# A change to a kernel

A Trainium2 kernel in raw Bass. Each change is traced through the code before it is run; then its result is given, and at the end why.

## The inputs

From the reference program:

~~~python
D_MODEL = 1024
BATCH = 1
SEQ = 256
DEPTH = 2
CHUNK = 64
N_HEADS = 16
HEAD_DIM = 64
IDX_HEADS = 8
IDX_DIM = 64
TOPK_MAX = 256
A_QBLOCK = 64
B_QBLOCK = 128
ROPE_THETA = 10000.0
D_FF = 2816
N_EXPERTS = 8
TOP_K = 2
RMS_EPS = 1e-6
kernel_name = "yoco_dsa_fox_moe_trunk"
_drawn_inputs = setup_inputs
def setup_inputs(seed: int = 0) -> dict:
    key = jax.random.key(seed)
    ks = jax.random.split(key, 20)
    n_a = DEPTH // 2
    n_b = DEPTH - n_a
    n_dense = (DEPTH + 1) // 2
    n_moe = DEPTH // 2
    hd = N_HEADS * HEAD_DIM
    a_in_width = 3 * hd + IDX_HEADS * IDX_DIM + IDX_DIM + IDX_HEADS
    out_scale = (2.0 * DEPTH) ** -0.5
    def w(k, shape, fan_in, extra=1.0):
        return jax.random.normal(k, shape, jnp.float32) * (fan_in ** -0.5) * extra
    def gain(k, shape):
        return 1.0 + 0.02 * jax.random.normal(k, shape, jnp.float32)
    return {
        "x": jax.random.normal(ks[0], (BATCH, SEQ, D_MODEL), jnp.float32),
        "a_norm": gain(ks[1], (n_a, D_MODEL)),
        "a_w_in": w(ks[2], (n_a, D_MODEL, a_in_width), D_MODEL),
        "a_w_out": w(ks[3], (n_a, hd, D_MODEL), hd, out_scale),
        "kv_norm": gain(ks[4], (D_MODEL,)),
        "w_kv": w(ks[5], (D_MODEL, 2 * hd + N_HEADS), D_MODEL),
        "b_f": 3.0 + 0.5 * jax.random.normal(ks[6], (N_HEADS,), jnp.float32),
        "b_norm": gain(ks[7], (n_b, D_MODEL)),
        "b_w_q": w(ks[8], (n_b, D_MODEL, hd), D_MODEL),
        "b_w_out": w(ks[9], (n_b, hd, D_MODEL), hd, out_scale),
        "ffn_norm": gain(ks[10], (DEPTH, D_MODEL)),
        "dense_w_gate_up": w(ks[11], (n_dense, D_MODEL, 2 * D_FF), D_MODEL),
        "dense_w_down": w(ks[12], (n_dense, D_FF, D_MODEL), D_FF, out_scale),
        "moe_router": w(ks[13], (n_moe, D_MODEL, N_EXPERTS), D_MODEL),
        "moe_w_gate_up": w(ks[14], (n_moe, N_EXPERTS, D_MODEL, 2 * D_FF), D_MODEL),
        "moe_w_down": w(ks[15], (n_moe, N_EXPERTS, D_FF, D_MODEL), D_FF, out_scale),
        "final_norm": gain(ks[16], (D_MODEL,)),
    }
def setup_inputs(seed=0):
    import zlib
    import numpy as np
    out = dict(_drawn_inputs(seed))
    spreads = {}
    factors = {'kv_norm': 3.601, 'b_norm': 8.0, 'final_norm': 2.862}
    for name, (base, spread) in spreads.items():
        noise = np.random.default_rng([zlib.crc32(name.encode()), seed]).standard_normal(out[name].shape)
        drawn = base * np.exp(spread * noise) if base else spread * noise
        out[name] = __import__('jax').numpy.asarray(drawn.astype(out[name].dtype))
    for name, factor in factors.items():
        out[name] = (out[name] * factor).astype(out[name].dtype)
    return out
~~~

## The kernel

This version passes the check below. Parts that the changes do not touch are left out, as marked.

~~~python
from contextlib import ExitStack
import numpy as np
import concourse.bass as bass
from concourse import mybir
F32 = mybir.dt.float32
F32R = mybir.dt.float32r
I32 = mybir.dt.int32
ALU = mybir.AluOpType
ACT = mybir.ActivationFunctionType
AX_X = mybir.AxisListType.X
P = 128
SEQ = 256
D = 1024
HEADS = 16
HD = 64
IDX_HEADS = 8
F = 2816
EXPERTS = 8
CHUNK = 64
TOPK = 64
EPS = 1e-6
T = SEQ // P
KC = D // P
FB = F // 256
HALF = 512
UNIT = 4 * HALF
A_TAIL = HD + IDX_HEADS
LOG = P + SEQ
BLOCKS = [
    ("tail_a", 0), ("rope_index", 0), ("rope_q", 0), ("rope_q", 1), ("rope_k", 0), ("rope_k", 1), ("v", 0), ("v", 1),
    ("res", 0), ("res", 1),
    ("copy_q", 0), ("copy_q", 1),
    ("copy_k", 0), ("copy_k", 1), ("tail_f", 0), ("v", 0), ("v", 1),
    ("res", 0), ("res", 1),
    ("router", 0),
]
WIDTH = {"tail_a": A_TAIL, "tail_f": HEADS, "router": EXPERTS}
B_A, B_OUT_A, B_Q, B_KV, B_OUT_B, B_ROUTER = range(0, 8), range(8, 10), range(10, 12), range(12, 17), range(17, 19), 19
B_FORGET = B_KV[2]
# ... lines 40 to 45 stand in the diff
    before = sum(1 if BLOCKS[i][0] in WIDTH else 2 for i in range(b))
    return before + (FFN_UNITS if b >= B_Q[0] else 0)
DENSE_U = first_unit(9) + 2
PRE = first_unit(B_ROUTER) + 1
MOE_UNITS = EXPERTS * FFN_UNITS
RING_PRE = 6
RING = 11
SPLIT = 3
TURN_LAG, PV_LAG, OUT_LAG, SPREAD_LAG = 2, 3, 4, 5
STEPS = HEADS + SPREAD_LAG
AHEAD = 3
ROUTE_EXP, ROUTE_CHOSEN, ROUTE_STEPS = 5, 9, 17
ZEROED = 4
NEG = -1e30
TAKEN = -3e38
def unit_words(u):
    for b, (kind, _) in enumerate(BLOCKS):
        if kind in WIDTH and first_unit(b) == u:
            return KC * WIDTH[kind]
    return UNIT
def gate_up_unit(b, half):
    return 3 * b - (1 if b else 0) + half
def down_unit(b, blocks=FB):
    return 3 * b + (4 if b < blocks - 1 else 2)
def expert_unit(n, what, half=0):
    second, n = divmod(n, EXPERTS * FB)
    at = gate_up_unit(n, half) if what == "gate_up" else down_unit(n, EXPERTS * FB)
    return second * MOE_UNITS + at
def dve_part(words):
    return (words * 21 // 32) // 8 * 8
# ... lines 76 to 78 left out
    def by(self, instruction, k=1):
# ... lines 80 to 82 left out
def trunk(nc, x, pre_stream, moe_stream, gain_cols, final_norm, b_f, consts, out):
    with ExitStack() as ctx:
# ... lines 85 to 102 left out
        bf_rows = sb("bf_rows", [P, HEADS])
        small = sb("small", [P, 480])
        flag = sb("flag", [P, 1], I32)
        ps = ctx.enter_context(nc.psum_tensor("ps", [P, 8, HALF], F32))
# ... lines 107 to 127 left out
        upper = cst[:, P:2 * P]
        ones = cst[:, 2 * P:3 * P]
# ... lines 130 to 136 left out
        neg_fT = by_column[0:HEADS // 2, :].rearrange("p (o t) -> p o t", o=2)
        at = [0]
        def part(n):
            at[0] += n
            assert at[0] <= 480
# ... lines 142 to 153 left out
        chosen = full_max[:, 0:16].rearrange("p (t n) -> p t n", t=T)
# ... lines 155 to 158 left out
        r_most = lf[:, 6:7]
# ... lines 160 to 181 left out
        route_step, route_exp, route_cum = sem("route_step"), sem("route_exp"), sem("route_cum")
# ... lines 183 to 210 left out
        def norm_of(b):
            return None if BLOCKS[b][0] == "res" else 0 if b in B_A else 2 if b < B_ROUTER else 3
# ... lines 213 to 230 left out
        def block_ready(eng, b, t):
            if t == 0:
                eng.wait_ge(tile0_done, b + 1)
            else:
                eng.wait_ge(used, units_of(b)[-1] + 1)
        def moe_used(eng, it, m):
            eng.wait_ge(used, it * (2 * FFN_UNITS) + (PRE + m + 1))
        def units_of(b):
            n = 1 if BLOCKS[b][0] in WIDTH else 2
            return range(first_unit(b), first_unit(b) + n)
        block = ctx.enter_context(nc.Block())
        @block.sync
        def _(sp):
# ... lines 244 to 262 left out
            for m in range(RING):
                if m < RING_PRE:
                    split_done(max(v for v in range(PRE) if v % RING_PRE == m) + 1)
                elif m == RING_PRE:
                    sp.wait_ge(pv_done, 2 * HEADS)
# ... lines 268 to 274 left out
            sp.wait_ge(route_step, ROUTE_STEPS)
            with sp.If(sp.value_load(flag[0:1, 0:1], min_val=0, max_val=1) > 0):
# ... lines 277 to 284 left out
        def _(act):
# ... lines 286 to 321 left out
                        nc.scalar.activation(kT[high, 1, 4 * c:4 * c + 4, tok], src[high], ACT.Copy).then_inc(turned_out, 1)
                    elif kind == "copy_q":
                        scale = HD ** -0.5
                        nc.scalar.activation(qT[low, 4 * c:4 * c + 4, tok], src[low], ACT.Copy, scale=scale)
                        nc.scalar.activation(qT_high[high, 4 * c:4 * c + 4, tok], src[high], ACT.Copy,
                                             scale=scale).then_inc(turned_out, 1)
                    else:
                        dst = qiT if kind == "rope_index" else qT
                        scale = HD ** -0.5 if kind.endswith("q") else 1.0
                        nc.scalar.activation(dst[:, 4 * c:4 * c + 4, tok], src, ACT.Copy, scale=scale).then_inc(turned_out, 1)
            def use(u):
                hi(u + AHEAD)
            def after_block(b):
                kind, c = BLOCKS[b]
                if kind in ("v", "copy_k", "copy_q"):
                    act.wait_ge(rstd_made, norm_of(b) + 1)
                if kind == "v":
                    for t in range(T):
                        block_ready(act, b, t)
                        nc.scalar.activation(val[:, t, c * HALF:(c + 1) * HALF], ps[:, bank_of(b, t), :], ACT.Copy,
                                             scale=rstd_of(b, t)).then_inc(evict_act, 1)
                if kind in ("copy_k", "copy_q"):
                    for t in range(T):
                        block_ready(act, b, t)
                        if t == 0 and b - 1 in TURNING:
                            act.wait_ge(block_turned, turn_no(b - 1, T - 1))
                        nc.scalar.activation(stage[:, t, :], ps[:, bank_of(b, t), :], ACT.Copy,
                                             scale=rstd_of(b, t)).then_inc(evict_act, 1)
            def blocks(bs):
# ... lines 351 to 356 stand in the diff
                        n = TAILS.index(b) + 1
                        act.wait_ge(tail_product, n)
                        width = WIDTH[BLOCKS[b][0]]
                        nc.scalar.activation(tailT[0:width, :], ps[0:width, bank_of(b, 0), 0:SEQ], ACT.Copy).then_inc(tail_copied, 1)
                    if s:
# ... lines 362 to 369 stand in the diff
                    if s:
                        spread(s, (2, 3))
# ... lines 372 to 378 stand in the diff
                            act.wait_ge(index_done, i + 1)
                            if i >= 2:
                                act.wait_ge(score_step, 2 * (i - 1))
                            nc.scalar.activation(relu[:, i % 2, :], ps[:, 6 + i % 2, 0:LOG], ACT.Relu).then_inc(relu_done, 1)
            def forget():
                act.wait_ge(f_step, 2)
                nc.scalar.activation(fe[:, :], fa[:, :], ACT.Exp, scale=-1.0).then_inc(f_exp, 1)
                act.wait_ge(f_exp, 1)
                nc.scalar.activation(fl[:, :], fe[:, :], ACT.Ln, bias=1.0).then_inc(f_ln, 1)
            def forget_rows():
                act.wait_ge(f_out, 2)
                act.dma_start(kT[HD:HD + 1, 0, :, :], neg_fT[:, 0, :]).then_inc(f_landed, 16)
                act.dma_start(kT[0:1, 1, :, :], neg_fT[:, 1, :]).then_inc(f_landed, 16)
            def attention(k):
                for n in range(STEPS):
                    if n < HEADS:
                        g = k * HEADS + n
                        act.wait_ge(masked, g + 1)
                        if n >= 2:
                            act.wait_ge(probs_turned, g - 1)
                        for t, cols in ((0, slice(0, P)), (1, slice(P, LOG))):
                            nc.scalar.activation(prob[:, n % 2, cols], logit[:, n % 2, cols], ACT.Exp,
                                                 bias=neg_max[:, 2 * n + t:2 * n + t + 1],
                                                 accum_out=row_sum[:, 2 * n + t:2 * n + t + 1]).then_inc(exp_done, 1)
                    m = n - TURN_LAG
                    if 0 <= m < HEADS:
                        g = k * HEADS + m
                        act.wait_ge(probs_turned, g + 1)
# ... lines 407 to 413 stand in the diff
            spread(0)
            for u in range(AHEAD - 1):
                hi(u)
            act.wait_ge(x_landed, 16)
            norm(0)
            hi(AHEAD - 1)
            blocks(B_A)
            attention(0)
            blocks(B_OUT_A)
            act.wait_ge(rstd_made, 2)
            for b in range(FB + 1):
                if b < FB:
                    use(DENSE_U + gate_up_unit(b, 0))
                if b >= 1:
                    act.wait_ge(hid_turned, b)
                    if b >= 3:
                        act.wait_ge(used, DENSE_U + down_unit(b - 3) + 1)
                    nc.scalar.activation(hid_hi[:, (b - 1) % 2, :, :],
                                         ps[:, 6 + (b - 1) % 2, :].rearrange("p (c n) -> p c n", c=2),
                                         ACT.Copy).then_inc(hid_hi_made, 1)
                if b < FB:
                    use(DENSE_U + gate_up_unit(b, 1))
                    for t in range(T):
                        if t == 0:
                            act.wait_ge(gu_tile0, b + 1)
                        else:
                            act.wait_ge(used, DENSE_U + gate_up_unit(b, 1) + 1)
                        if b >= 1:
                            act.wait_ge(hid_done, T * (b - 1) + t + 1)
                        nc.scalar.activation(silu[:, t, :], ps[:, gate_bank(b, t), 0:256], ACT.Silu,
                                             scale=rstd[:, 2 + t:3 + t]).then_inc(silu_done, 1)
                if 1 <= b < FB - 1:
                    use(DENSE_U + down_unit(b - 1))
            use(DENSE_U + down_unit(FB - 2))
            spread(3)
            use(DENSE_U + down_unit(FB - 1))
            act.wait_ge(added, 4)
            norm(2)
            blocks(B_Q)
            blocks(B_KV)
            attention(1)
            blocks(B_OUT_B)
            blocks([B_ROUTER])
# ... lines 457 to 462 stand in the diff
                act.wait_ge(landed[s], it * (16 * 2 * FFN_UNITS // RING) + 16 * n)
                moe_used(act, it, m - SPLIT)
                nc.scalar.activation(w_hi[:, (PRE + m) % SPLIT, :], raw_at(s, UNIT), ACT.Copy).then_inc(hi_made, 1)
            def tokens_out(it, e, buf):
                for c in range(KC):
                    if c % 4 == 0:
                        act.wait_ge(gathered, it * 4 + (2 * e + c // 4 + 1))
                    nc.scalar.activation(x_hi[:, c, buf * P:(buf + 1) * P],
                                         ps[:, 6 + c // 4, (c % 4) * P:(c % 4 + 1) * P], ACT.Copy,
                                         scale=gains[:, 4 * KC + c:4 * KC + c + 1]).then_inc(token_hi, 1)
            def silu_moe(it, n):
                moe_used(act, it, expert_unit(n, "gate_up", 1))
                act.wait_ge(hid_done, it * (2 * FB) + (T * FB + n - 1))
                nc.scalar.activation(silu[:, n % 2, :], ps[:, 2 + n % 2, 0:256], ACT.Silu).then_inc(silu_done, 1)
            def hid_moe(it, n):
                act.wait_ge(hid_turned, it * (2 * FB) + (FB + n + 1))
                moe_used(act, it, 3 * (n - 2) + 4)
                nc.scalar.activation(hid_hi[:, n % 2, :, 0:P],
                                     ps[:, 4 + n % 2, 0:256].rearrange("p (c n) -> p c n", c=2),
                                     ACT.Copy).then_inc(hid_hi_made, 1)
            def split_behind(it, m, last):
                if not last or m + AHEAD < MOE_UNITS * (m // MOE_UNITS + 1):
                    hi_moe(it, m + AHEAD)
            def expert(it, e, last):
                for b in range(2, FB if last else FB + 2):
                    n = FB * e + b
                    hid_moe(it, n - 1)
                    split_behind(it, expert_unit(n, "gate_up", 0), last)
                    if b == 7 and not last:
# ... lines 492 to 506 left out
            def experts(second):
                e0, n0, m0 = EXPERTS * second, EXPERTS * FB * second, MOE_UNITS * second
                if second:
                    for m in range(m0, m0 + AHEAD):
                        hi_moe(0, m)
                tokens_out(0, e0, 0)
                hi_moe(0, m0 + AHEAD)
                silu_moe(0, n0)
                hi_moe(0, m0 + AHEAD + 1)
                hid_moe(0, n0)
                hi_moe(0, m0 + AHEAD + 2)
                silu_moe(0, n0 + 1)
                hi_moe(0, m0 + AHEAD + 3)
                hi_moe(0, m0 + AHEAD + 4)
# ... lines 521 to 526 left out
            with act.If(act.value_load(flag[0:1, 0:1], min_val=0, max_val=1) > 0):
# ... lines 528 to 531 left out
        def _(dve):
            def lo(u):
                words = words_of(u)
                s, _ = raw_slot(u)
                n = dve_part(words)
                dve.wait_ge(hi_made, u + 1)
                nc.vector.tensor_tensor(w_lo[:, u % SPLIT, 0:n], raw_at(s, n), w_hi[:, u % SPLIT, 0:n].bitcast(F32),
                                        ALU.subtract).then_inc(lo_made_dve, 1)
# ... lines 540 to 550 left out
            def spread(s, rounds=range(KC // 2)):
                for j in rounds:
                    for c in (2 * j, 2 * j + 1):
# ... lines 554 to 557 left out
                        if g is None:
                            ins = nc.vector.tensor_tensor(x_lo[:, c, :], src, hi_part, ALU.subtract)
                        else:
                            ins = nc.vector.scalar_tensor_tensor(x_lo[:, c, :], src, gains[:, g * KC + c:g * KC + c + 1],
# ... lines 562 to 564 left out
            def rope(b):
                kind, _ = BLOCKS[b]
                heads = 1 if kind == "tail_a" else 8
                for t in range(T):
# ... lines 569 to 581 left out
                    for j in range(2):
                        ins = nc.vector.scalar_tensor_tensor(w[:, :, j, :], src[:, :, 1 - j, :], rstd_of(b, t),
# ... lines 584 to 586 left out
            def forget():
                b = B_FORGET
                for t in range(T):
                    block_ready(dve, b, t)
                    nc.vector.scalar_tensor_tensor(fz[:, t, :], ps[:, bank_of(b, t), 0:HEADS], rstd_of(b, t), bf_rows[:, :],
# ... lines 592 to 600 left out
            def forget_out():
                dve.wait_ge(f_cum, 1)
                nc.vector.tensor_copy(f_tok.rearrange("p t n -> p (t n)"), ps[:, 6, 0:2 * HEADS]).then_inc(f_out, 1)
                nc.vector.tensor_scalar(neg_fT, ps[0:HEADS // 2, 7, :].rearrange("c (o t) -> c o t", o=2), -1.0, None, ALU.mult).then_inc(f_out, 1)
# ... lines 605 to 617 left out
                        block_ready(dve, b, t)
                        nc.vector.tensor_scalar(r_in[:, t, 0:EXPERTS], ps[:, bank_of(b, t), 0:EXPERTS], rstd_of(b, t), None,
                                                ALU.mult).then_inc(evict_dve, 1)
            scores = Count(score_step)
            spans = ((slice(0, P), slice(0, P)), (slice(P, LOG), slice(2 * P, LOG)))
            def add_scores():
                for i in range(IDX_HEADS):
                    dve.wait_ge(relu_done, i + 1)
                    if i:
                        dve.wait_ge(score_step, scores.n)
                    for t, (cols, _) in enumerate(spans):
                        if i == 0:
                            scores.by(nc.vector.tensor_scalar(score[:, cols], relu[:, 0, cols], wi[:, t, 0:1], None, ALU.mult))
                        else:
                            scores.by(nc.vector.scalar_tensor_tensor(score[:, cols], relu[:, i % 2, cols], wi[:, t, i:i + 1],
                                                                     score[:, cols], ALU.mult, ALU.add))
                dve.wait_ge(score_step, scores.n)
                for t, (_, own) in enumerate(spans):
                    scores.by(nc.vector.tensor_tensor(score[:, own], score[:, own], chunk_mask, ALU.add))
                dve.wait_ge(score_step, scores.n)
            def choose_keys():
                for t, (cols, _) in enumerate(spans):
                    scores.by(nc.vector.max(top8[:, t, :], score[:, cols]))
                dve.wait_ge(score_step, scores.n)
                for t, (cols, _) in enumerate(spans):
                    scores.by(nc.vector.match_replace(score[:, cols], top8[:, t, :], score[:, cols], TAKEN))
                dve.wait_ge(score_step, scores.n)
            rounds = [0]
            def blocks(bs):
# ... lines 647 to 660 stand in the diff
                        choose_keys()
                        rounds[0] += 1
                    if b == 6:
                        assert rounds[0] * 8 == TOPK
                        nc.vector.tensor_scalar(masks[:, :], score[:, :], TAKEN / 2, NEG, ALU.is_gt, ALU.mult).then_inc(mask_made, 1)
                    after_block(b)
                    if s:
# ... lines 668 to 674 stand in the diff
                    if n < HEADS:
                        g = k * HEADS + n
                        dve.wait_ge(logits_done, g + 1)
                        if n >= 2:
                            dve.wait_ge(exp_done, 2 * (g - 1))
                        for t, cols in ((0, slice(0, P)), (1, slice(P, LOG))):
                            src, dst = ps[:, n % 2, cols], logit[:, n % 2, cols]
                            add = (masks if k == 0 else causal)[:, cols]
                            steps.by(nc.vector.tensor_tensor_reduce(dst, src, add, 1.0, TAKEN, ALU.add, ALU.max,
                                                                    row_max[:, 2 * n + t:2 * n + t + 1]))
                        dve.wait_ge(max_step, steps.n)
                        two = slice(2 * n, 2 * n + 2)
                        if k == 0:
                            nc.vector.tensor_scalar(neg_max[:, two], row_max[:, two], -1.0, None, ALU.mult).then_inc(masked, 1)
                        else:
                            steps.by(nc.vector.tensor_tensor(full_max[:, two], row_max[:, two], f_tok[:, :, n], ALU.add))
                            dve.wait_ge(max_step, steps.n)
                            nc.vector.tensor_tensor(neg_max[:, two], f_tok[:, :, n], full_max[:, two], ALU.subtract).then_inc(masked, 1)
                    m = n - OUT_LAG
                    if 0 <= m < HEADS:
                        g = k * HEADS + m
                        two = slice(2 * m, 2 * m + 2)
                        dve.wait_ge(exp_done, 2 * (g + 1))
                        nc.vector.reciprocal(row_inv[:, two], row_sum[:, two]).then_inc(inv_made, 1)
                        dve.wait_ge(inv_made, g + 1)
                        dve.wait_ge(pv_done, g + 1)
# ... lines 701 to 707 stand in the diff
            steps = Count(max_step)
            dve.wait_ge(small_landed, 32)
            spread(0)
            for u in range(AHEAD - 1):
                lo(u)
            norm(0)
            lo(AHEAD - 1)
            dve.wait_ge(consts_landed, 16)
            blocks(B_A)
            dve.wait_ge(mask_made, 1)
            attention(0)
            blocks(B_OUT_A)
            for b in range(FB + 1):
                if b < FB:
                    lo(DENSE_U + gate_up_unit(b, 0) + AHEAD)
                if b >= 1:
                    dve.wait_ge(hid_hi_made, b)
                    nc.vector.tensor_tensor(hid_lo[:, (b - 1) % 2, :, :],
                                            ps[:, 6 + (b - 1) % 2, :].rearrange("p (c n) -> p c n", c=2),
                                            hid_hi[:, (b - 1) % 2, :, :].bitcast(F32), ALU.subtract).then_inc(hid_lo_made, 1)
                if b < FB:
                    lo(DENSE_U + gate_up_unit(b, 1) + AHEAD)
                    for t in range(T):
                        dve.wait_ge(silu_done, T * b + t + 1)
                        if b >= 1 and t == 0:
                            dve.wait_ge(hid_turned, b)
                        nc.vector.scalar_tensor_tensor(hid[:, t, :], ps[:, gate_bank(b, t), 256:512], rstd[:, 2 + t:3 + t], silu[:, t, :],
                                                       ALU.mult, ALU.mult).then_inc(hid_done, 1)
                if 1 <= b < FB - 1:
                    lo(DENSE_U + down_unit(b - 1) + AHEAD)
            lo(DENSE_U + down_unit(FB - 2) + AHEAD)
# ... lines 739 to 747 left out
            lo(DENSE_U + down_unit(FB - 1) + AHEAD)
# ... lines 749 to 751 left out
            dve.wait_ge(f_out, 2)
            attention(1)
            blocks(B_OUT_B)
            route = Count(route_step)
            def link(ins):
                route.by(ins)
                dve.wait_ge(route_step, route.n)
            nc.vector.memset(r_in[:, :, EXPERTS:14], TAKEN).then_inc(route_step, 1)
            nc.vector.memset(r_rep[:, :, :], TAKEN).then_inc(route_step, 1)
            route.n = 2
            blocks([B_ROUTER])
            dve.wait_ge(evict_dve, n_dve)
            dve.wait_ge(route_step, 2)
            for t in range(T):
                route.by(nc.vector.max(r_top[:, t, :], r_in[:, t, :]))
            dve.wait_ge(route_step, route.n)
            link(nc.vector.tensor_scalar(r_neg, r_top[:, :, 0], -1.0, None, ALU.mult))
            assert route.n == ROUTE_EXP
            link(nc.vector.tensor_copy(r_rep[:, :, 0:2], r_top[:, :, 0:2]))
            for t in range(T):
                route.by(nc.vector.match_replace(r_out[:, t, :], r_rep[:, t, :], r_in[:, t, :], -TAKEN))
            dve.wait_ge(route_step, route.n)
            link(nc.vector.tensor_scalar(chosen, r_out[:, :, 0:EXPERTS], -TAKEN / 2, None, ALU.is_gt))
            assert route.n == ROUTE_CHOSEN
            dve.wait_ge(route_exp, 2)
            link(nc.vector.tensor_tensor(gate, r_exp, chosen, ALU.mult))
            link(nc.vector.tensor_reduce(r_den, gate, AX_X, ALU.add))
            link(nc.vector.reciprocal(r_inv, r_den))
            for t in range(T):
                route.by(nc.vector.tensor_scalar(gate[:, t, :], gate[:, t, :], r_inv[:, t:t + 1], None, ALU.mult))
# ... lines 782 to 790 stand in the diff
                i = (PRE + m) % SPLIT
                dve.wait_ge(hi_made, it * 66 + (PRE + m + 1))
                nc.vector.tensor_tensor(w_lo[:, i, 0:n], raw_at(s, n), w_hi[:, i, 0:n].bitcast(F32),
                                        ALU.subtract).then_inc(lo_made_dve, 1)
            def column(table, t, it, e):
                e = e % EXPERTS
                if isinstance(it, int):
                    return table[:, t, e + 2 * it:e + 2 * it + 1]
                return table[:, t, bass.ds(it * 2 + e, 1)]
            def pick_tokens(it, e):
                dve.wait_ge(gathered, it * 4 + 2 * e)
                for t in range(T):
                    ins = nc.vector.tensor_scalar(pick[:, t, :], iota1, column(slot, t, it, e), column(chosen, t, it, e),
                                                  ALU.is_equal, ALU.mult)
                    ins.then_inc(pick_made, 1)
            def pick_gates(it, e):
                dve.wait_ge(block_turned, it * 2 + (TURNED + e))
                for t in range(T):
                    ins = nc.vector.tensor_scalar(pick_gate[:, t, :], iota1, column(slot, t, it, e), column(gate, t, it, e),
                                                  ALU.is_equal, ALU.mult)
                    ins.then_inc(gate_picked, 1)
            def tokens_out(it, e, buf):
                for c in range(KC):
                    dve.wait_ge(token_hi, it * (2 * KC) + (KC * e + 4 * (c // 4 + 1)))
                    nc.vector.scalar_tensor_tensor(x_lo[:, c, buf * P:(buf + 1) * P],
                                                   ps[:, 6 + c // 4, (c % 4) * P:(c % 4 + 1) * P],
                                                   gains[:, 4 * KC + c:4 * KC + c + 1],
                                                   x_hi[:, c, buf * P:(buf + 1) * P].bitcast(F32),
                                                   ALU.mult, ALU.subtract).then_inc(token_lo, 1)
            def hid_moe(it, n):
# ... lines 821 to 828 left out
            def split_behind(it, m, last):
                if not last or m + AHEAD < MOE_UNITS * (m // MOE_UNITS + 1):
                    lo_moe(it, m + AHEAD)
            def expert(it, e, last):
                for b in range(2, FB if last else FB + 2):
                    n = FB * e + b
                    hid_lo_moe(it, n - 1)
                    if b == FB + 1:
                        add_experts(it, e)
                    split_behind(it, expert_unit(n, "gate_up", 0), last)
                    if b == 4 and not last:
                        pick_tokens(it, e + 1)
                    if b == 5:
                        pick_gates(it, e)
                    if b == 7 and not last:
                        tokens_out(it, e + 1, (e + 1) % 2)
                    hid_moe(it, n)
                    split_behind(it, expert_unit(n, "gate_up", 1), last)
                    if b == FB:
                        y_out_of_psum(it, e)
                    split_behind(it, expert_unit(n - 1, "down"), last)
                if last:
                    hid_lo_moe(it, FB * e + FB - 1)
                    y_out_of_psum(it, e)
                    add_experts(it, e)
            def y_out_of_psum(it, e):
                moe_used(dve, it, expert_unit(FB * e + FB - 1, "down"))
                nc.vector.tensor_copy(y_out[:, HALF:D], ps[:, 1, :]).then_inc(evict_dve, 1)
            def add_experts(it, e):
                for q in range(4):
                    t, c = q // 2, q % 2
# ... lines 860 to 865 stand in the diff
                    dve.wait_ge(gate_picked, 2 * EXPERTS)
                    dve.wait_ge(pick_made, 2 * EXPERTS)
                    nc.vector.tensor_scalar(slot, slot, -float(P), None, ALU.add).then_inc(shifted, 1)
                    dve.wait_ge(shifted, 1)
# ... lines 870 to 875 stand in the diff
                lo_moe(0, m0 + AHEAD + 1)
                hid_lo_moe(0, n0)
                lo_moe(0, m0 + AHEAD + 2)
                hid_moe(0, n0 + 1)
                lo_moe(0, m0 + AHEAD + 3)
                lo_moe(0, m0 + AHEAD + 4)
                with dve.Fori(0, EXPERTS // 2 - 1) as it:
                    for p in range(2):
                        expert(it, e0 + p, False)
                expert(0, e0 + EXPERTS - 2, False)
                expert(0, e0 + EXPERTS - 1, True)
            experts(0)
            with dve.If(dve.value_load(flag[0:1, 0:1], min_val=0, max_val=1) > 0):
                experts(1)
            nc.vector.tensor_copy(top8[:, 0, 0:1], row_sum[:, 0:1]).then_inc(h_final, 1)
            norm(4)
            dve.wait_ge(gain_landed, 16)
            for t in range(T):
                nc.vector.scalar_tensor_tensor(xhat[:, t, :], h[:, t, :], rstd[:, 8 + t:9 + t], fin_gain,
                                               ALU.mult, ALU.mult).then_inc(out_made, 1)
        @block.gpsimd
        def _(pool):
            def lo_part(i, s, words):
                n = dve_part(words)
                nc.gpsimd.tensor_tensor(w_lo[:, i, n:words], raw[:, s * UNIT + n:s * UNIT + words],
                                        w_hi[:, i, n:words].bitcast(F32), ALU.subtract).then_inc(lo_made_pool, 1)
            def lo(u):
                pool.wait_ge(hi_made, u + 1)
                lo_part(u % SPLIT, raw_slot(u)[0], words_of(u))
# ... lines 905 to 918 left out
            assert len(zeros) == ZEROED
            for u in range(AHEAD):
                lo(u)
            for b in range(len(BLOCKS)):
                if b == B_Q[0]:
                    pool.wait_ge(pv_done, HEADS)
                    pool.wait_ge(lo_made_pool, DENSE_U + AHEAD)
# ... lines 926 to 929 left out
                    for u in range(DENSE_U, DENSE_U + FFN_UNITS):
                        lo(u + AHEAD)
                for u in units_of(b):
                    lo(u + AHEAD)
                if b in ROPING:
                    rope(b)
            def stream(first, last):
                with pool.Fori(first, last) as j:
                    for m in range(FFN_UNITS):
                        pool.wait_ge(hi_made, j * FFN_UNITS + (PRE + AHEAD + m + 1))
                        lo_part((PRE + AHEAD + m) % SPLIT, (AHEAD + m) % RING, UNIT)
            def tail(base):
                for m in range(base + MOE_UNITS - FFN_UNITS + AHEAD, base + MOE_UNITS):
                    lo(PRE + m)
            stream(0, EXPERTS - 1)
            tail(0)
            with pool.If(pool.value_load(flag[0:1, 0:1], min_val=0, max_val=1) > 0):
                for m in range(MOE_UNITS, MOE_UNITS + AHEAD):
                    lo(PRE + m)
# ... lines 949 to 951 left out
        def _(pe):
# ... lines 953 to 960 left out
            def spread(s, rounds=range(KC // 2)):
                src = xhat if s in (SPREAD_A, SPREAD_B) else h
                for j in rounds:
                    if s == 0 and j == 0:
                        pe.wait_ge(x_landed, 16)
                    elif s in (SPREAD_A, SPREAD_B):
                        pe.wait_ge(head_out, 2 * (HEADS * (s == SPREAD_B) + 4 * (j + 1)))
                    elif s in (2, 6):
                        pe.wait_ge(*evict_of((B_OUT_A if s == 2 else B_OUT_B)[j // 2], T - 1))
# ... lines 970 to 978 left out
            def project_tail(b, s=None):
                width = WIDTH[BLOCKS[b][0]]
                wh, wl = split_of(units_of(b)[0])
# ... lines 982 to 992 left out
            def project(b, s=None):
                if b in TAILS:
                    return project_tail(b, s)
                us = units_of(b)
# ... lines 997 to 1026 left out
            def blocks(bs, s):
                for b in bs:
# ... lines 1029 to 1036 left out
                    if b == B_FORGET + 1:
# ... lines 1038 to 1047 left out
            def attention(k):
                for n in range(STEPS):
                    if n < HEADS:
                        g = k * HEADS + n
# ... lines 1052 to 1060 left out
                    if 0 <= m < HEADS:
                        g = k * HEADS + m
# ... lines 1063 to 1068 left out
                    m = n - PV_LAG
                    if 0 <= m < HEADS:
                        g = k * HEADS + m
# ... lines 1072 to 1084 left out
            def forget():
                pe.wait_ge(consts_landed, 16)
                pe.wait_ge(f_step, 3)
                l0, l1 = lf[:, 0:HEADS], lf[:, HEADS:2 * HEADS]
                pe.matmul(ps[:, 6, 0:HEADS], upper, l0, start=True, stop=True)
                pe.matmul(ps[:, 6, HEADS:2 * HEADS], ones, l0, start=True, stop=False)
                pe.matmul(ps[:, 6, HEADS:2 * HEADS], upper, l1, start=False, stop=True)
                pairs = HEADS // 2
                for o in range(2):
                    even_or_odd = slice(o, HEADS, 2)
                    tile0, tile1 = slice(o * SEQ, o * SEQ + P), slice(o * SEQ + P, (o + 1) * SEQ)
                    pe.matmul(ps[0:pairs, 7, tile0], l0[:, even_or_odd], upper, start=True, stop=True)
                    pe.matmul(ps[0:pairs, 7, tile1], l0[:, even_or_odd], ones, start=True, stop=False)
                    mm = pe.matmul(ps[0:pairs, 7, tile1], l1[:, even_or_odd], upper, start=False, stop=True)
# ... lines 1099 to 1131 left out
                        mm.then_inc(used, 1)
                    if 1 <= b < FB and i == 0:
                        dense_turn(b - 1)
                if b >= 1:
                    n = b - 1
                    pe.wait_ge(hid_lo_made, n + 1)
                    wh, wl = split_of(DENSE_U + down_unit(n))
                    for c in range(2):
                        for t in range(T):
                            toks = slice(t * P, (t + 1) * P)
                            for k in range(2):
                                cols = slice(k * D + c * HALF, k * D + (c + 1) * HALF)
                                mm = mm3(ps[:, 2 * t + c, :], hid_hi[:, n % 2, k, toks], hid_lo[:, n % 2, k, toks],
                                         wh[:, cols], wl[:, cols], n == 0 and k == 0, n == FB - 1 and k == 1)
                        if n == FB - 1 and c == 0:
                            mm.then_inc(down_half, 1)
                        if n == FB - 2 and c == 0:
                            dense_turn(FB - 1)
                    mm.then_inc(used, 1)
            spread(3)
            blocks(B_Q, 3)
            blocks(B_KV, 4)
            pe.wait_ge(turned_out, turn_no(B_KV[1], T - 1))
            pe.wait_ge(*evict_of(B_KV[-2], T - 1))
            pe.wait_ge(f_landed, 32)
            pe.wait_ge(ones_made, 2)
            attention(1)
            blocks(B_OUT_B, SPREAD_B)
            blocks([B_ROUTER], 6)
# ... lines 1161 to 1169 stand in the diff
                pe.wait_ge(lo_made_pool, it * (2 * FFN_UNITS) + (PRE + m + 1))
                i = (PRE + m) % SPLIT
                return w_hi[:, i, :], w_lo[:, i, :]
            def gather(it, e):
                pe.wait_ge(pick_made, it * 4 + 2 * (e + 1))
                if e >= 1:
                    pe.wait_ge(added, it * 8 + 4 * e)
                for c in range(KC):
                    for t in range(T):
                        mm = pe.matmul(ps[:, 6 + c // 4, (c % 4) * P:(c % 4 + 1) * P], xhat[:, t, c * P:(c + 1) * P],
                                       pick[:, t, :], start=(t == 0), stop=(t == T - 1))
                    if c % 4 == 3:
                        mm.then_inc(gathered, 1)
            def gate_up(it, n, i):
                if i == 0:
                    pe.wait_ge(hid_done, it * (2 * FB) + (T * FB + n - 1))
                wh, wl = split_of_moe(it, expert_unit(n, "gate_up", i))
                buf = n // FB % 2
                toks = slice(buf * P, (buf + 1) * P)
                for k in range(4):
                    c = 4 * i + k
                    mm = mm3(ps[:, 2 + n % 2, :], x_hi[:, c, toks], x_lo[:, c, toks],
                             wh[:, k * HALF:(k + 1) * HALF], wl[:, k * HALF:(k + 1) * HALF], c == 0, c == KC - 1)
                mm.then_inc(used, 1)
            def turn_hid(it, n):
                pe.wait_ge(hid_done, it * (2 * FB) + (T * FB + n + 1))
                pe.wait_ge(hid_lo_made, it * (2 * FB) + (FB + n - 1))
                if n % FB == 8:
                    pe.wait_ge(turned_out, it * 2 + (TURNED + n // FB + 1))
# ... lines 1199 to 1250 left out
            def experts(second):
                e0, n0 = EXPERTS * second, EXPERTS * FB * second
# ... lines 1253 to 1267 left out
            with pe.If(pe.value_load(flag[0:1, 0:1], min_val=0, max_val=1) > 0):
                experts(1)
def constants():
    row, col = np.arange(P)[:, None], np.arange(P)[None, :]
    upper = (row <= col).astype(np.float32)
# ... lines 1273 to 1280 left out
    return np.concatenate([np.eye(P), upper, np.ones((P, P)), np.broadcast_to(col + 1.0, (P, P)), chunks, causal,
                           by_tile(np.concatenate([cos, cos], 1)), by_tile(np.concatenate([-sin, sin], 1))],
                          1).astype(np.float32)
def kernel(x, a_norm, a_w_in, a_w_out, kv_norm, w_kv, b_f, b_norm, b_w_q, b_w_out, ffn_norm, dense_w_gate_up,
# ... lines 1285 to 1302 left out
    hd = HEADS * HD
# ... lines 1304 to 1323 left out
    assert len(pre) == PRE
# ... lines 1325 to 1338 left out
~~~

## The check

Each version is built for the chip and then run in the instruction-level simulator with its race detector on. The run must end, and the outputs must be finite and agree with the reference within bounds. A version can fail by a data race, a semaphore race, a deadlock, NaN or inf, wrong values, a read of memory that it has not written, or a refusal by the build. The simulator fills memory that was never written with NaN and refuses most reads of bytes that still belong to an earlier tile.

## Change 1, to the kernel above

~~~diff
--- before.py
+++ after.py
@@ -40,6 +40,7 @@
 SPREAD_BEHIND = {B_OUT_A[-1]: 2, B_Q[-1]: 4, B_OUT_B[-1]: 6}
 NORM_BEHIND = {B_OUT_A[-1]: 1, B_OUT_B[-1]: 3}
 BEFORE_ATTENTION = (B_A[-1], B_KV[-1])
+BEFORE_ROUTING = (B_OUT_B[-1], B_ROUTER)
 SPREAD_A, SPREAD_B = 1, 5
 FFN_UNITS = 3 * FB
 def first_unit(b):
@@ -351,6 +352,8 @@
                 for b in bs:
                     s = SPREAD_BEHIND.get(b)
                     first, last = units_of(b)[0], units_of(b)[-1]
+                    if b == B_FORGET + 2:
+                        forget_rows()
                     if first != last:
                         use(first)
                     else:
@@ -362,8 +365,6 @@
                         spread(s, (0, 1))
                     if b == B_FORGET + 1:
                         forget()
-                    if b == B_FORGET + 2:
-                        forget_rows()
                     if b - 1 in TURNING:
                         turn_out(b - 1)
                     after_block(b)
@@ -372,7 +373,7 @@
                     if b in NORM_BEHIND:
                         act.wait_ge(*evict_of(b, T - 1))
                         norm(NORM_BEHIND[b])
-                    if b not in BEFORE_ATTENTION:
+                    if b not in BEFORE_ATTENTION + BEFORE_ROUTING:
                         use(last)
                     if b == 3:
                         for i in range(IDX_HEADS):
@@ -407,7 +408,7 @@
                         if m >= 2:
                             act.wait_ge(pv_done, g - 1)
                         nc.scalar.activation(probT[:, m % 2, :], ps[:, 4 + m % 2, 0:LOG], ACT.Copy).then_inc(probT_made, 1)
-                    if n == PV_LAG:
+                    if n == HEADS:
                         use(units_of(BEFORE_ATTENTION[k])[-1])
                     if spread_round(n) is not None:
                         spread((SPREAD_A, SPREAD_B)[k], [spread_round(n)])
@@ -457,6 +458,8 @@
             act.wait_ge(route_step, ROUTE_EXP)
             for t in range(T):
                 nc.scalar.activation(r_exp[:, t, :], r_in[:, t, 0:EXPERTS], ACT.Exp, bias=r_neg[:, t:t + 1]).then_inc(route_exp, 1)
+            for b in BEFORE_ROUTING:
+                use(units_of(b)[-1])
             def hi_moe(it, m):
                 s = m % RING
                 _, n = raw_slot(PRE + m)
@@ -647,14 +650,14 @@
                 for b in bs:
                     s = SPREAD_BEHIND.get(b)
                     first, last = units_of(b)[0], units_of(b)[-1]
+                    if b == B_FORGET + 2:
+                        forget_out()
                     if first != last:
                         lo(first + AHEAD)
                     if s:
                         spread(s, (0, 1))
                     if b == B_FORGET + 1:
                         forget_sum()
-                    if b == B_FORGET + 2:
-                        forget_out()
                     if b == 3:
                         add_scores()
                     for _ in range({4: 2, 5: 2, 6: 4}.get(b, 0)):
@@ -668,7 +671,7 @@
                         spread(s, (2, 3))
                     if b in NORM_BEHIND:
                         norm(NORM_BEHIND[b])
-                    if b not in BEFORE_ATTENTION:
+                    if b not in BEFORE_ATTENTION + BEFORE_ROUTING:
                         lo(last + AHEAD)
             def attention(k):
                 for n in range(STEPS):
@@ -701,7 +704,7 @@
                         for t in range(T):
                             nc.vector.tensor_scalar(xhat[:, t, m * HD:(m + 1) * HD], ps[:, 6 + m % 2, t * HD:(t + 1) * HD],
                                                     row_inv[:, 2 * m + t:2 * m + t + 1], None, ALU.mult).then_inc(head_out, 1)
-                    if n == PV_LAG:
+                    if n == HEADS + 2:
                         lo(units_of(BEFORE_ATTENTION[k])[-1] + AHEAD)
                     if spread_round(n) is not None:
                         spread((SPREAD_A, SPREAD_B)[k], [spread_round(n)])
@@ -782,9 +785,6 @@
             dve.wait_ge(route_step, route.n)
             dve.wait_ge(route_cum, 1)
             link(nc.vector.tensor_copy(slot, ps[:, 6, 0:16].rearrange("p (t n) -> p t n", t=T)))
-            link(nc.vector.tensor_reduce(r_most, ps[:, 6, 16:24], AX_X, ALU.max))
-            link(nc.vector.tensor_scalar(flag[:, :], r_most, float(P), None, ALU.is_gt))
-            assert route.n == ROUTE_STEPS
             def lo_moe(it, m):
                 s = m % RING
                 n = dve_part(UNIT)
@@ -860,6 +860,11 @@
                     dve.wait_ge(scattered, it * 8 + (4 * e + q + 1))
                     cols = h[:, t, c * HALF:(c + 1) * HALF]
                     nc.vector.tensor_tensor(cols, ps[:, 6 + q % 2, :], cols, ALU.add).then_inc(added, 1)
+            def overflow_flag():
+                dve.wait_ge(route_cum, 2)
+                link(nc.vector.tensor_reduce(r_most, ps[:, 7, 0:8], AX_X, ALU.max))
+                link(nc.vector.tensor_scalar(flag[:, :], r_most, float(P), None, ALU.is_gt))
+                assert route.n == ROUTE_STEPS
             def experts(second):
                 e0, n0, m0 = EXPERTS * second, EXPERTS * FB * second, MOE_UNITS * second
                 if second:
@@ -870,6 +875,10 @@
                     for m in range(m0, m0 + AHEAD):
                         lo_moe(0, m)
                 pick_tokens(0, e0)
+                if not second:
+                    overflow_flag()
+                    for b in BEFORE_ROUTING:
+                        lo(units_of(b)[-1] + AHEAD)
                 tokens_out(0, e0, 0)
                 lo_moe(0, m0 + AHEAD)
                 hid_moe(0, n0)
@@ -1161,9 +1170,9 @@
             pe.wait_ge(route_step, ROUTE_CHOSEN)
             pe.matmul(ps[:, 6, 0:8], upper, chosen[:, 0, :], start=True, stop=True)
             pe.matmul(ps[:, 6, 8:16], ones, chosen[:, 0, :], start=True, stop=False)
-            pe.matmul(ps[:, 6, 8:16], upper, chosen[:, 1, :], start=False, stop=True)
-            pe.matmul(ps[:, 6, 16:24], ones, chosen[:, 0, :], start=True, stop=False)
-            pe.matmul(ps[:, 6, 16:24], ones, chosen[:, 1, :], start=False, stop=True).then_inc(route_cum, 1)
+            pe.matmul(ps[:, 6, 8:16], upper, chosen[:, 1, :], start=False, stop=True).then_inc(route_cum, 1)
+            pe.matmul(ps[:, 7, 0:8], ones, chosen[:, 0, :], start=True, stop=False)
+            pe.matmul(ps[:, 7, 0:8], ones, chosen[:, 1, :], start=False, stop=True).then_inc(route_cum, 1)
             pe.wait_ge(xhat_made, T)
             def split_of_moe(it, m):
                 pe.wait_ge(lo_made_dve, it * (2 * FFN_UNITS) + (PRE + m + 1))
~~~

### Trace

1. Hunks in order.
- A new list, `BEFORE_ROUTING`, holds blocks 18 and 19.
- ACT `forget_rows()` moves ahead of `use(first)` in block 16. It touches `kT`, `f_out` and `f_landed`.
- ACT `use(last)` for blocks 18 and 19 moves behind the `r_exp` activations. It touches `w_hi` and `hi_made`.
- The attention `use` moves from n = 3 to n = 16 on ACT, and the matching `lo` moves from n = 3 to n = 18 on DVE.
- DVE `forget_out()` moves ahead of `lo(first + AHEAD)`.
- DVE `lo(last)` for blocks 18 and 19 moves into `experts(0)`. It touches `w_lo` and `lo_made_dve`.
- The two flag links leave the routing chain and become `overflow_flag()`, called after `pick_tokens`. It reads `ps[:, 7, 0:8]` and writes `r_most` and `flag`.
- PE puts the totals in bank 7 instead of bank 6, and `route_cum` now counts to 2.

2. Does the deferred splitting keep unit order? `first_unit(B_ROUTER)` is PRE-1, so block 18 owns PRE-3 and PRE-2. `use(first)` of block 18 makes `hi(PRE)`. The deferred loop makes `hi(PRE+1)` and then `hi(PRE+2)`. DVE makes `lo(PRE)`, then later PRE+1 and PRE+2, and after them `lo_moe(0, m0 + AHEAD)`, which is PRE+3. Pool runs `lo(u + AHEAD)` in the same order behind `hi_made`. The order closes on those calls.

3. Could the delay starve PE before routing? The router needs unit PRE-1, made by block 17's `lo(last + AHEAD)` with last = PRE-4. Block 18 needs PRE-3 (the attention deferral, PRE-6+3) and PRE-2 (block 17's first). None of these is deferred past the router. ACT waits for `route_step` 5, which DVE reaches without `hi(PRE+1)`. DVE asks for `hi_made` of PRE+1 only after `route_exp` 2 has passed, and ACT issues that hi right after its exps. No cycle shows.

4. Attention deferral: STEPS = 16 + 5 = 21, so n = 16 and n = 18 are both reached. For k = 0 the unit is the last of block 7 plus 3, which is the first unit of block 9 and so is consumed after attention. DVE at n = 18 waits for an hi that ACT issues at n = 16. ACT's n = 16 work needs `probs_turned` and `pv_done` for heads near 14; DVE's masking ended at n = 15. For k = 1 the unit is PRE-3, first consumed in block 18. This closes.

5. Forget hunks: `forget_out` waits for `f_cum` 1, which PE's `forget()` supplies after `f_step` 3. DVE's `forget_sum` and ACT's `forget` both run in block 15, ahead of either wait. The units PE needs through block 16 end at PRE-6, and DVE's `lo(last + AHEAD)` of block 15 is PRE-9+3 for the first and PRE-8+3 for the last, so they exist. ACT's `act.wait_ge(f_out, 2)` therefore ends. Block 15 is `v` and is not a copied block, and moving the DMA ahead of `use(first)` crosses no `kT` turn.

6. `route_step` count: two memsets give 2, two maxes 4, `r_neg` 5, `r_rep` copy 6, match_replace 8, `chosen` 9, gate product 10, sum 11, reciprocal 12, two gate scalings 14, `slot` 15. `overflow_flag` adds 16 and 17, and its assert `route.n == ROUTE_STEPS` holds. The call sits under `if not second`, so it is traced once. SP's wait for 17 is still met. `link` is defined in the same DVE function.

7. `route_cum`: the increment on the third matmul gives 1 and the one on the fifth gives 2. All come from PE in one order; the Trainium skill's tensor-engine page states that MATMULs start and complete in program order. So `wait_ge(route_cum, 1)` covers `ps[:, 6, 0:16]`, and PE's following bank 7 matmuls touch a different bank from the `slot` copy. The bank 7 group opens with `start=True` and adds once. The reduce reads PSUM on the VectorE with an SBUF output, which is legal.

8. Who next writes bank 7 after the totals? `gather` does: `pe.matmul(ps[:, 6 + c // 4, (c % 4) * P:...]`. For c = 0 to 3 it fills bank 6. For c = 4 it writes `ps[:, 7, 0:128]`, which covers the totals in `ps[:, 7, 0:8]`. Its waits for e = 0 are only `pe.wait_ge(pick_made, 2)`; the `added` wait needs e >= 1. There is no wait between c = 3 and c = 4.

9. What does `pick_made` = 2 prove? Before the change, DVE finished the flag reduce (its `link` waits for completion) and only then ran `pick_tokens`, so the gather was behind the read. Now the DVE order is `pick_tokens(0, e0)`, which makes `pick_made` 2, and then `overflow_flag()` with `link(nc.vector.tensor_reduce(r_most, ps[:, 7, 0:8], ...))`. The release comes before the read. Could another wait order them? `route_cum` runs from PE to DVE, so it orders the totals before the read and says nothing about the gather. `xhat_made` T is waited for before the definitions, and no printed line makes it follow the reduce. `lo_made_dve` for PRE+1 does follow the reduce, but it is waited for in `split_of_moe`, inside `gate_up`, and not in `gather`. The lines of PE's `experts` are left out; the diff adds no PE wait there.

10. Is the suspicion only about timing? Eight bank 6 matmuls stand between the release and the first bank 7 write, while the reduce is short, so the values may well come out right. The order is still unguarded: PE's `start=True` write and DVE's read share bank 7 on every quadrant. The Trainium skill's PSUM page says a TensorE write and a VectorE read of one bank and quadrant at once raise a collision, and asks for a semaphore guard by bank.

11. Flag readers: DVE's `lo(PRE+1)` follows the completed flag links, so later `lo_made_dve`, `used` and `hi_made` values carry the flag write on to PE, ACT and Pool before their `value_load`. No printed line adds a further fault.

12. Weighing: splitting order, counts and deadlock risks closed. What remains is step 9: the bank 7 gather for expert 0 is released by `pick_made`, which precedes the reduce of bank 7. It is met on the first expert in every run, as a pair of accesses that nothing printed orders. A wait in the left-out PE `experts` lines is the only escape. The forecast is a data race on PSUM bank 7.

Verdict before the run: it fails with a data race (chance of passing: 14 in 100).

### Result

The version failed with a data race.

~~~text
PsumBankConflict: PSUM bank conflict (core 0): PE WRITE(ps) and the earlier DVE READ(ps) both use PSUM bank 7, partitions 0-31, and nothing orders them: the earlier instruction is DVE instruction #570 and engine PE is only synchronized with DVE instructions through #569.
Prior Instruction I-4264 : DVE TensorReduce wait:S[route_cum]>=2 out=[dt.float32@small_set+366:[[480, 128], [1, 1]]] in=[dt.float32@ps_set+3584:[[4096, 128], [1, 8]]] op=AluOpType.max axis=AxisListType.X  update:S[route_step]++1
Current Instruction I-9471 :  PE Matmult out=[dt.float32@ps_set+3584:[[4096, 128], [1, 128]]] in=[dt.float32@score_set:[[384, 128], [1, 128]], dt.float32@xhat_set+512:[[2048, 128], [1, 128]]] start_tensor_calc=True stop_tensor_calc=False tile_size=(128, 128) tile_position=(0, 0) 
Prior Instruction Traceback:
  File
~~~

## Trying a fix

Step 9 found this fault: DVE #570 is the `TensorReduce` of `ps[:, 7, 0:8]`, and PE's synchronization through #569 fits `pick_made` 2. The `gather` Matmult into bank 7 needs a PE wait on `route_step` before c = 4, keeping the deferred flag. The traceback is cut.

~~~diff
--- before.py
+++ after.py
@@ -1185,4 +1185,6 @@
                     pe.wait_ge(added, it * 8 + 4 * e)
                 for c in range(KC):
+                    if e == 0 and c == 4:
+                        pe.wait_ge(route_step, ROUTE_STEPS)
                     for t in range(T):
                         mm = pe.matmul(ps[:, 6 + c // 4, (c % 4) * P:(c % 4 + 1) * P], xhat[:, t, c * P:(c + 1) * P],
~~~

The reduce gives `route_step` 16 and the flag write 17, so the wait puts both ahead of expert 0's first bank 7 matmul. DVE reaches 17 with only `route_cum` 2, which PE has issued before `gather`, so no cycle arises. The bank 6 matmuls stay ahead of the wait. The remaining risk is a hidden fault in the deferred splits or in left-out lines; the counts traced for those splits make it small. Chance of passing: 88 in 100.

The patched version passed the check.

The run confirms that the PE wait ends the reported bank 7 conflict and brings no deadlock; the patched version was not run on a chip. It cures the fault. `route_step` 16 would already cover the read; 17 adds the flag write. Given up is the overlap of expert 0's bank 7 half of `gather` with the flag write; its overlap with the reduce was the fault. `overflow_flag()` ahead of `pick_tokens(0, e0)` would also order the read and the matmul, but it would take back the flag's move behind the release.

## Why change 1 failed

The deciding rule is the Trainium skill's PSUM page: guard by bank and quadrant. Before the change both flag links completed ahead of `pick_tokens`, so `pick_made` implied that the read was done, and `gather` needed no wait of its own for it. A chip would be exposed too: if the accesses coincide, it raises `PSUM_COLLISION` and the reader mostly gets wrong data. Whether eight bank 6 matmuls always outlast the reduce is not run.

The trace in hindsight. Step 9 decided it: `pick_made` 2 precedes the reduce, and `route_cum` orders only the totals before the read. The eight matmuls of step 10 (c = 0 to 3, two tiles each) and step 6's route counts 15, 16 and 17 recount correctly.

Step 9's absence of a PE wait rested partly on the left-out `experts` lines; the message settles it. Step 5's turning and forget order and step 11's flag readers also leaned on left-out lines. The patched version keeps those moves and passes, which settles step 5's for the simulator only. Its wait for `route_step` 17 also gives PE a direct order behind the flag write, so the pass does not test step 11's chain by itself. Step 10's remark that values may come out right is a guess, not run.

To carry over. When a PSUM read moves behind the semaphore increment that releases TensorE, find the next matmul into that bank and check that some wait that PE makes ahead of it follows the read's completion; a wait that orders only the earlier write does not protect the read.
